# A change to a kernel

A Trainium2 kernel in Tile for eight cores. Each change is traced through the code before it is run; then its result is given, and at the end why.

## The inputs

From the reference program:

~~~python
D_MODEL = 1024
BATCH = 1
SEQ = 256
DEPTH = 2
N_BRANCH = 4
BRANCH_WIDTH = 256
SGU_HEADS = 4
SGU_HEAD_DIM = BRANCH_WIDTH // SGU_HEADS
SGU_CHUNK = 128
CONV_WIDTH = 3
POOL_WINDOWS = (2, 4, 8, 16)
POOL_GROUPS = len(POOL_WINDOWS)
POOL_GROUP_DIM = BRANCH_WIDTH // POOL_GROUPS
GLA_HEADS = 4
GLA_DK = 32
GLA_DV = BRANCH_WIDTH // GLA_HEADS
GLA_RANK = 16
GLA_TAU = 16.0
GLA_CHUNK = 64
D_FF = 2816
N_EXPERTS = 8
TOP_K = 2
EPS = 1e-6
A_COLS = 2 * BRANCH_WIDTH
B_COLS = 3 * BRANCH_WIDTH
C_COLS = BRANCH_WIDTH
D_COLS = 2 * GLA_HEADS * GLA_DK + 2 * GLA_HEADS * GLA_DV + GLA_RANK
G_COLS = N_BRANCH * D_MODEL
IN_COLS = A_COLS + B_COLS + C_COLS + D_COLS + G_COLS
SPLITS = (A_COLS, A_COLS + B_COLS, A_COLS + B_COLS + C_COLS, A_COLS + B_COLS + C_COLS + D_COLS)
N_DENSE = (DEPTH + 1) // 2
N_MOE = DEPTH // 2
kernel_name = "hybrid_gated_multimixer_moe_trunk"
~~~

The reference program's inputs, by name, type and shape, before any split over the cores:

~~~text
x: bfloat16 [1, 256, 1024]
norm_mix: bfloat16 [2, 1024]
w_in: bfloat16 [2, 1024, 6416]
b_gate: bfloat16 [2, 4, 1024]
sgu_w: bfloat16 [2, 4, 128, 128]
sgu_b: bfloat16 [2, 4, 128]
sgu_norm: bfloat16 [2, 256]
conv_w: bfloat16 [2, 3, 256]
conv_b: bfloat16 [2, 256]
pool_w: bfloat16 [2, 4, 64, 64]
pool_scale: bfloat16 [2, 256]
gla_wg2: bfloat16 [2, 16, 128]
gla_bg: bfloat16 [2, 128]
gla_norm: bfloat16 [2, 64]
branch_proj: bfloat16 [2, 4, 256, 1024]
w_out: bfloat16 [2, 1024, 1024]
norm_ffn: bfloat16 [2, 1024]
ffn_w1: bfloat16 [1, 1024, 2816]
ffn_w3: bfloat16 [1, 1024, 2816]
ffn_w2: bfloat16 [1, 2816, 1024]
moe_router: bfloat16 [1, 1024, 8]
moe_w1: bfloat16 [1, 8, 1024, 2816]
moe_w3: bfloat16 [1, 8, 1024, 2816]
moe_w2: bfloat16 [1, 8, 2816, 1024]
final_norm: bfloat16 [1024]
~~~

## The kernel

This version passes the check below. Parts that the changes do not touch are left out, as marked.

~~~python
import ml_dtypes
import numpy as np
import concourse.bass as bass
from concourse import mybir
BF = mybir.dt.bfloat16
HF = mybir.dt.float16
F32 = mybir.dt.float32
ACT = mybir.ActivationFunctionType
OP = mybir.AluOpType
AX = mybir.AxisListType
GROUPS = [list(range(8))]
EPS = 1e-6
SH = ("core_a", "core_b", "hbm")
S, D, F = 256, 1024, 2816
FL = F // 8
CAP = 128
A0, B0, C0, D0, G0 = 0, 512, 1280, 1536, 2320
ET = mybir.EngineType
I32 = mybir.dt.int32
def input_shard_spec():
    return {
        "norm_ffn": (None, SH),
# ... lines 23 to 37 left out
def _tables():
    p = np.arange(128)[:, None]
    f = np.arange(128)[None, :]
    ident = (p == f).astype(np.float32)
    ones = np.ones((128, 128), np.float32)
    upper = (p <= f).astype(np.float32)
    iota = np.broadcast_to(np.arange(256)[None, :], (128, 256))
    rep = (p % 32 == f % 32).astype(np.float32)
    const = np.concatenate([ident, ones, upper, iota, rep], axis=1)
    band = np.zeros((8, 128, 2, 256), np.float32)
    for r in range(8):
# ... lines 49 to 56 left out
def kernel(tc, ins, outs):
    nc = tc.nc
    with tc.manual_schedule(engines={ET.SP, ET.PE, ET.Activation, ET.DVE, ET.Pool}):
        _kernel(tc, nc, ins, outs[0])
def _kernel(tc, nc, ins, out):
# ... lines 62 to 65 left out
    def dep(a, b, sync=False):
        cls = mybir.DependencyClass.Sync if sync else mybir.DependencyClass.NoSync
        tc.add_manual_dep(a.ins, b.ins.name, mybir.DependencyInfo(cls, mybir.DependencyReason.DATA), reason="order")
    def flip(q):
        return q + 1 - (q % 2) * 2
    import contextlib
    with contextlib.ExitStack() as st:
        cpool = st.enter_context(tc.sbuf_pool(name="cpool", bufs=1))
        wpool = st.enter_context(tc.sbuf_pool(name="wpool", bufs=1))
        apool = st.enter_context(tc.sbuf_pool(name="apool", bufs=1))
        tpool = st.enter_context(tc.sbuf_pool(name="tpool", bufs=1))
        tf = st.enter_context(tc.sbuf_pool(name="tf", bufs=12))
        tb = st.enter_context(tc.sbuf_pool(name="tb", bufs=7))
        psum = st.enter_context(tc.psum_pool(name="psum", bufs=8))
        def ps(name, dtype=F32):
            return psum.tile([128, 512 if dtype == F32 else 1024], dtype, name=name, tag="ps")
        def tft(name):
            return tf.tile([128, S], F32, name=name, tag="tf")
        stream = []
        LEAD = 1.8
        def wdma(out_, in_, us, gate=True):
            d = sp.dma_start(out=out_, in_=in_)
            if gate:
                t, j = 0.0, len(stream) - 1
                while j >= 0 and t < LEAD:
                    t += stream[j][1]
                    j -= 1
                if j >= 0:
                    dep(d, stream[j][0], sync=True)
            stream.append((d, us))
            return d
        def load_branch_w(l):
            w = ins["w_in"][l].rearrange("(k p) n -> p k n", p=128)
            wb = wpool.tile([128, 8, 448], BF, name=f"wb{l}", tag="wb")
            pool_e.memset(wb[:, :, 144:160], 0.0)
            def ld(a, z, src, n=None):
                wdma(wb[:, :, a:z], w[:, :, src if n is None else bass.ds(src, n)], 0.73 if z - a > 32 else 0.45, l > 0)
            h, own, oth = pid_s // 2, pid_s * 32, flip(pid_s) * 32
            ld(128, 144, slice(D0 + 768, D0 + 784))
# ... lines 105 to 117 left out
        def load_gate_w(l):
            w = ins["w_in"][l].rearrange("(k p) n -> p k n", p=128)
            wg = wpool.tile([128, 4, 8, 128], BF, name=f"wg{l}", tag="wg")
            for i in range(4):
                for j in range(2):
                    load_small(1)
                    wdma(
                        wg[:, i, 4 * j : 4 * j + 4], w[:, 4 * j : 4 * j + 4, bass.ds(pid_s * 128 + (G0 + i * D), 128)], 0.73
                    )
            return wg
        def load_proj_w(l):
            wp = wpool.tile([128, 8, 128], BF, name=f"wp{l}", tag="wp")
            for i in range(4):
                wdma(wp[32 * i : 32 * i + 32], ins["branch_proj"][l, i].rearrange("(r c) n -> c r n", c=32), 0.36)
            return wp
        def load_out_w(l):
            t = wpool.tile([128, 8, 128], BF, name=f"wo{l}", tag="wo")
            v_ = ins["w_out"][l].rearrange("(k p) n -> p k n", p=128)
            return t, [(t[:, 4 * j : 4 * j + 4], v_[:, 4 * j : 4 * j + 4], 0.73) for j in range(2)]
        x_tok = apool.tile([128, 2, D], BF, name="x_tok", tag="big1")
        const = cpool.tile([128, const_np.shape[1]], HF, name="const")
# ... lines 139 to 142 left out
        pid_g = pool_e.partition_id()
        ident = const[:, 0:128]
        ones = const[:, 128:256]
        upper = const[:, 256:384]
# ... lines 147 to 149 left out
        mh = cpool.tile([128, 2], F32, name="mh")
        dve.memset(mh[:], -0.5)
        warm = cpool.tile([128, 1], F32, name="warm")
        dve.memset(warm[:], 0.0)
        zer = cpool.tile([128, S], F32, name="zer")
        dve.memset(zer[:], 0.0)
        rown = cpool.tile([8, 128], BF, name="rown")
        act.dma_start(out=rown[:], in_=ins["norm_mix"][0].rearrange("(k p) -> k p", p=128))
        rowa = cpool.tile([10, 128], BF, name="rowa")
        rowb = cpool.tile([12, 128], BF, name="rowb")
        rowc = cpool.tile([5, 128], BF, name="rowc")
        wb, wg, wp, wo = [None, None], [None, None], [None, None], [None, None]
        wg2 = cpool.tile([16, 2, 32], BF, name="wg2")
        band = cpool.tile([128, 2, 256], HF, name="band")
        sgw = cpool.tile([128, 2, 128], BF, name="sgw")
        sgb = cpool.tile([1, 2, 128], BF, name="sgb")
        sgn = cpool.tile([128, 2, 32], BF, name="sgn")
        pw = cpool.tile([64, 2, 32], BF, name="pw")
        rt = cpool.tile([128, 8], BF, name="rt")
        oh8 = cpool.tile([128, 8], HF, name="oh8")
        x_own = apool.tile([128, 2, 128], BF, name="x_own")
        wg2r = cpool.tile([16, 2, 4, 32], BF, name="wg2r")
        cx = cpool.tile([128, S + 2], HF, name="cx")
        cs = cpool.tile([128, 2], F32, name="cs")
        halfc = cpool.tile([128, 2, 32], BF, name="halfc")
        ident32 = cpool.tile([128, 128], F32, name="ident32")
        ones32 = cpool.tile([128, 128], F32, name="ones32")
# ... lines 177 to 191 left out
        wb[0] = load_branch_w(0)
        pool_e.tensor_copy(ident32[:], ident)
        pool_e.tensor_copy(wg2r[:], wg2[:].unsqueeze(2).broadcast_to([16, 2, 4, 32]))
        with nc.allow_non_contiguous_dma(reason="small parameter loads"):
# ... lines 196 to 211 left out
        def load_small(n):
            with nc.allow_non_contiguous_dma(reason="small parameter loads"):
                for _ in range(min(n, len(small))):
                    o_, i_ = small.pop(0)
                    sp.dma_start(out=o_, in_=i_)
        sp.dma_start(out=x_own[:], in_=ins["x"][0][:, bass.ds(pid_s * 128, 128)].rearrange("(n p) d -> p n d", p=128))
        wg[0] = load_gate_w(0)
        load_small(100)
        wp[0] = load_proj_w(0)
        zdum = zer[:].bitcast(HF)
        def keep_warm(n):
            p = ps("pdum")
            for _ in range(n):
                pe.matmul(p[:, 0:512], zdum[:, 0:128], zdum[:, 0:512], start=True, stop=True)
        act.activation(warm[:], warm[:], ACT.Softplus)
        keep_warm(8)
        identb = cpool.tile([128, 128], BF, name="identb")
        dve.tensor_copy(identb[:], ident)
        pta = ps("pta", BF)
        pe.transpose(pta[:, 0:8], rown[:], identb[0:8, 0:8])
        g0f = cpool.tile([128, 8], F32, name="g0f")
        dve.tensor_copy(g0f[:], pta[:, 0:8])
        ss0 = cpool.tile([128, 2], F32, name="ss0")
        junk = apool.tile([128, D], BF, name="junk", tag="junk")
        act.activation(junk[:], x_tok[:, 0], ACT.Square, accum_out=ss0[:, 0:1])
        act.activation(junk[:], x_tok[:, 1], ACT.Square, accum_out=ss0[:, 1:2])
        hT = apool.tile([128, 8, S], HF, name="hT0", tag="xa")
        pts = [ps(f"pt{kk}", BF) for kk in range(2)]
# ... lines 240 to 243 left out
        for k in range(8):
            a = (k % 4) * 256
            if k >= 6:
                act.activation(hT[:, k], pts[k // 4][:, a : a + 256], ACT.Copy, scale=g0f[:, k : k + 1])
            else:
                dve.tensor_scalar(hT[:, k], pts[k // 4][:, a : a + 256], g0f[:, k : k + 1], None, OP.mult)
        def make_r(name, ss):
            r = tpool.tile([128, 6], F32, name=f"r_{name}", tag="r4")
            dve.tensor_scalar(r[:, 0:2], ss, 1.0 / D, EPS, OP.mult, OP.add)
            pool_e.tensor_tensor(r[:, 0:2], r[:, 0:2], mh[:], OP.pow)
            dve.tensor_scalar(r[:, 4:6], ss, EPS / D, EPS * EPS, OP.mult, OP.add)
            dg = None
            if name != "f0":
                dg = tft(f"dg_{name}")
                dve.tensor_scalar(dg[:, 0:128], ident32[:], r[:, 0:1], None, OP.mult)
                act.activation(dg[:, 128:256], ident32[:], ACT.Copy, scale=r[:, 1:2])
            dve.tensor_tensor(r[:, 2:4], r[:, 0:2], r[:, 0:2], OP.mult)
            return r, dg
        def make_prb(name, dg):
            p = ps(f"prb_{name}")
            pe.matmul(p[:, 0:S], ones32[:], dg[:], start=True, stop=True)
            return p
        def make_rb(name, p):
            rb = tpool.tile([128, S], F32, name=f"rb_{name}", tag="rb")
            act.copy(rb[:], p[:, 0:S])
            return rb
        class Group:
            def __init__(self, *outs):
                self.outs = outs
                self.block = tc.collective(replica_groups=GROUPS, shared_outs=[o[:] for o in outs], sems=len(outs))
                self.cc = self.block.__enter__()
            def send(self, i, src, pat):
                if pat.startswith("all"):
                    return self.cc.remote_dma_broadcast_einops(
                        self.outs[i][:].rearrange("p r f -> p (r f)"),
                        src[:].rearrange("p r f -> p (r f)"),
                        remote_sem=self.cc.sems[i],
                        rearrange="R p (S f) -> S p (R f)",
                    )
                return self.cc.remote_dma_broadcast_einops(self.outs[i][:], src, remote_sem=self.cc.sems[i], repeat=pat)
            def wait(self, i, inc):
                self.cc.wait_inc(self.cc.sems[i], inc, acquire=[self.outs[i][:]])
                return self.outs[i]
            def allgather(self, i, src):
                return self.wait(i, self.send(i, src, "R p f -> S p R f"))
            def alltoall(self, i, src):
                return self.wait(i, self.send(i, src, "all"))
            def close(self):
                self.block.__exit__(None, None, None)
        def dest(name, tag, f=S, dtype=HF):
            return apool.tile([128, 8, f], dtype, name=name, tag=tag)
        def dest_s(name, w_=1):
            return apool.tile([128, 8, 2, w_], F32, name=f"ssa_{name}", tag=f"ssa{w_}")
        spin = cpool.tile([128, 1], F32, name="spin")
        def norm_exchange(name, gcol, grp, base, route=False, sums_first=False, warmers=8):
            xg = tb.tile([128, S], HF, name=f"xg_{name}", tag="tb")
            dve.tensor_scalar(xg[:], xres[:], pf[:, gcol : gcol + 1], None, OP.mult)
            sq = tb.tile([128, S], BF, name=f"sq_{name}", tag="tb")
            act.activation(sq[:], xres[:], ACT.Square)
            w_ = 9 if route else 1
            p1 = ps(f"pss_{name}")
            p1v = p1[:, 0 : 2 * w_].rearrange("p (n e) -> p n e", n=2)
            if route:
                ptt = ps("pxt", HF)
                for n in range(2):
                    pe.matmul(p1v[:, n, 1:9], xg[:, n * 128 : n * 128 + 128], rt[:], start=True, stop=True)
                for n in range(2):
                    pe.transpose(ptt[:, n * 128 : n * 128 + 128], xg[:, n * 128 : n * 128 + 128], ident)
                xg = tpool.tile([128, 2, 128], HF, name="xtk")
                dve.tensor_copy(xg[:], ptt[:, 0:256].rearrange("p (n f) -> p n f", n=2))
            for n in range(2):
                pe.matmul(p1v[:, n, 0:1], sq[:, n * 128 : n * 128 + 128], ones[:, 0:1], start=True, stop=True)
            keep_warm(warmers)
            ss1 = tpool.tile([128, 2, w_], F32, name=f"ss1_{name}", tag="ss1")
            sums = dve.tensor_copy(ss1[:], p1v)
            pat = "R p n f -> S p n R f" if route else "R p f -> S p R f"
            def send_x():
                return grp.send(base, xg[:], pat)
            def send_s():
                return grp.send(base + 1, ss1[:], "R p n f -> S p R n f")
            if route or sums_first:
# ... lines 325 to 328 left out
                xa = grp.wait(base, i0)
            else:
                i0 = send_x()
                i1 = send_s()
# ... lines 333 to 336 left out
            ss = tpool.tile([128, 2, w_], F32, name=f"ss_{name}", tag="ss")
# ... lines 338 to 341 left out
        scT = cpool.tile([128, 2, S], HF, name="scT")
        sgwT, cdiag = [None, None], [None, None]
        C_G2, C_GG = 2.0 * 0.7978845608028654 * 0.044715, 1.0 / 0.044715
        def prep_bias():
            ptb = ps("ptb", BF)
            pe.transpose(ptb[:, 0:10], rowa[:], identb[0:10, 0:10])
            hbs = cpool.tile([128, 10], F32, name="hbs")
            dve.tensor_scalar(hbs[:, 0:2], ptb[:, 0:2], -1.0, None, OP.mult)
            dve.tensor_scalar(hbs[:, 2:10], ptb[:, 2:10], 0.5, None, OP.mult)
            return hbs
        pf = cpool.tile([128, 17], F32, name="pf")
        def prep_branch():
# ... lines 354 to 358 left out
            cd = cpool.tile([128, 6, 32], BF, name="cdiag")
            dve.tensor_tensor(
                cd[32:64],
                ident[32:64, 32:64].unsqueeze(1).broadcast_to([32, 6, 32]),
                pf[32:64, 2:8].unsqueeze(2).broadcast_to([32, 6, 32]),
                OP.mult,
            )
            t = cpool.tile([128, 2, 128], BF, name="sgwT")
# ... lines 367 to 375 left out
        def prep_gains():
            ptb = ps("ptd", BF)
            pe.transpose(ptb[:, 0:5], rowc[:], identb[0:5, 0:5])
            dve.tensor_copy(pf[:, 12:17], ptb[:, 0:5])
        hbs = xres = None
        def mixer(l, hT, r, dg, grp):
            nonlocal hbs, xres
            b, g = wb[l], wg[l]
            def tgroup(name, lhs, m):
                p = ps(name)
                for k in range(8):
                    pe.matmul(p[0:m, 0:S], lhs(k), hT[:, k], start=(k == 0), stop=(k == 7))
                return p
            y = apool.tile([128, S], HF, name=f"y{l}", tag="y")
            sg = apool.tile([128, 4, S], HF, name=f"sg{l}", tag="sg")
# ... lines 391 to 397 left out
            kq = tb.tile([128, S], HF, name=f"kq{l}", tag="tb")
            if l:
                rb = make_rb(f"m{l}", prb)
            act.copy(kq[64:128], p4[64:128, 0:S])
            if not l:
                rb = make_rb(f"m{l}", prb)
            glr = tpool.tile([16, S], HF, name=f"glr{l}", tag="glr")
# ... lines 405 to 408 left out
            for j in range(2):
                a = 64 + 32 * j
                pkq.append(ps(f"pkq{l}_{j}"))
                pe.matmul(pkq[j][:, 0:S], rep4[a : a + 32], kq[a : a + 32], start=True, stop=True, tile_position=(a, 0))
            pk, pq = pkq
            pv = ps(f"pv{l}")
            pvv = pv[:, 0:384].rearrange("p (n c) -> p n c", n=2)
            def pv_mm(n):
                for k in range(8):
                    pe.matmul(
                        pvv[:, n], hT[:, k, n * 128 : n * 128 + 128], b[:, k, 256:448], start=(k == 0), stop=(k == 7)
                    )
            pv_mm(0)
            pg = ps(f"pg{l}")
            pe.matmul(pg[:, 0:S], wg2r[:, l].rearrange("p a c -> p (a c)"), glr[:], start=True, stop=True)
            spl = tft(f"spl{l}")
            act.activation(spl[:], pg[:, 0:S], ACT.Softplus, scale=-1.0, bias=hbs[:, l : l + 1])
            act.activation(warm[:], warm[:], ACT.Tanh)
            pv_mm(1)
# ... lines 428 to 433 left out
            e1 = tft(f"e1{l}")
            act.activation(e1[:], cum[:], ACT.Exp, scale=1.0 / 16, bias=cs[:, 0:1])
            e2 = tft(f"e2{l}")
            act.activation(e2[:], cum[:], ACT.Exp, scale=-1.0 / 16, bias=cs[:, 1:2])
            vz = tpool.tile([128, 2, 128], HF, name=f"vz{l}", tag="vz")
            for n in range(2):
                dve.tensor_scalar(vz[:, n], pvv[:, n, 0:128], r[:, n : n + 1], None, OP.mult)
            v = vz[:, :, 0:64]
            vq = tpool.tile([128, 2, 64], F32, name=f"vq{l}", tag="vq")
# ... lines 443 to 447 left out
            gv = tpool.tile([128, 2, 64], HF, name=f"gv{l}", tag="gv")
            for n in range(2):
                act.activation(gv[:, n], pvv[:, n, 128:192], ACT.Copy, scale=r[:, 2 + n : 3 + n])
            if l == 0:
                pool_e.tensor_tensor(sgn[:], sgn[:], halfc[:], OP.mult)
            dve.scalar_tensor_tensor(vq[:], vq[:], C_GG, v, OP.add, OP.mult)
            act.activation(vq[:], vq[:], ACT.Tanh, scale=C_G2 / 2)
            if l == 0:
                prep_branch()
# ... lines 457 to 459 left out
            v2 = tpool.tile([128, 2, 64], F32, name=f"v2{l}", tag="v2")
            dve.scalar_tensor_tensor(v2[:], vq[:], 1.0, v, OP.add, OP.mult)
            nv = tpool.tile([128, 2], F32, name=f"nv{l}", tag="nv")
            nrm = tpool.tile([128, 2], F32, name=f"nrm{l}", tag="nrm")
            jk = tpool.tile([128, 64], F32, name=f"jk{l}", tag="jk")
            uq = tft(f"uq{l}")
            def gate_mm(i):
                return tgroup(f"pgate{l}_{i}", lambda k: g[:, i, k], 128)
            def gate_part(i, p, ks):
                for k in ks:
                    pe.matmul(p[:, 0:S], g[:, i, k], hT[:, k], start=(k == 0), stop=(k == 7))
            def gate_ev(i, p):
                gs = tft(f"gs{l}_{i}")
                dve.tensor_tensor(gs[:], p[:, 0:S], rb[:], OP.mult)
                c = 2 + 4 * l + i
                act.activation(sg[:, i], gs[:], ACT.Tanh, scale=0.5, bias=hbs[:, c : c + 1])
            pg0 = gate_mm(0)
            pcs = []
            for n in range(4):
                pc = ps(f"pc{l}_{n}")
                pcs.append(pc)
                for s_ in range(n // 2 + 1):
                    m_ = 64 if n % 2 == 0 and s_ == n // 2 else 128
                    pe.matmul(
                        pc[0:m_, s_ * 64 : s_ * 64 + 64],
                        khat[32 * n : 32 * n + 32, s_ * 128 : s_ * 128 + m_],
                        qdec[32 * n : 32 * n + 32, 64 * n : 64 * n + 64],
                        start=True,
                        stop=True,
                        tile_position=(32 * n, 0),
                    )
            dve.tensor_tensor(scT[0:64, 0, 0:64], pcs[0][0:64, 0:64], upper[0:64, 0:64], OP.mult)
            dve.tensor_tensor(scT[:, 0, 64:128], pcs[1][:, 0:64], upper[:, 64:128], OP.mult)
            act.copy(scT[:, 0, 128:192], pcs[2][:, 0:64])
            for n in range(2):
                act.activation(jk[:], v2[:, n], ACT.Square, accum_out=nv[:, n : n + 1])
# ... lines 496 to 502 left out
            th = tft(f"th{l}")
            act.activation(th[:], p1s[:], ACT.Tanh, scale=0.5)
            pg1 = ps(f"pgate{l}_1")
            gate_part(1, pg1, range(4))
            pm = ps(f"pm{l}")
            for n in range(2):
                pe.matmul(pm[0:32, n * 128 : n * 128 + 128], ones[0:1, 0:32], sgb[:, l], start=(n == 0), stop=False)
            po = ps(f"po{l}")
            pe.matmul(po[:, 0:64], scT[:, 0, 0:128], gv[:, 0], start=True, stop=True)
            pe.matmul(po[:, 64:128], scT[:, 0, 128:256], gv[:, 0], start=True, stop=False)
            pe.matmul(po[:, 64:128], scT[:, 1, 128:256], gv[:, 1], start=False, stop=True)
            for n in range(2):
                act.activation(jk[:], po[:, n * 64 : n * 64 + 64], ACT.Square, accum_out=nrm[:, n : n + 1])
            dve.scalar_tensor_tensor(uq[0:32], uq[0:32], C_GG, p1s[0:32], OP.add, OP.mult)
            dve.scalar_tensor_tensor(nrm[:], nrm[:], 1.0 / 64, r[:, 4:6], OP.mult, OP.add)
            pool_e.tensor_tensor(nrm[:], nrm[:], mh[:], OP.pow)
            act.activation(th[0:32], uq[0:32], ACT.Tanh, scale=C_G2 / 2)
            pcv = ps(f"pcv{l}")
            for i in range(3):
# ... lines 522 to 528 left out
            pl = tpool.tile([64, S], HF, name=f"pl{l}", tag="pl")
            act.copy(pl[:], pp[0:64, 0:S])
            vn = tpool.tile([128, 2, 32], HF, name=f"vn{l}", tag="vn")
            for n in range(2):
                dve.scalar_tensor_tensor(vn[:, n], v2[:, n, 0:32], nv[:, n : n + 1], sgn[:, l], OP.mult, OP.mult)
            dve.scalar_tensor_tensor(y[32:64], pcv[32:64, 0:S], pf[32:64, l : l + 1], p1s[64:96], OP.add, OP.mult)
            for n in range(2):
                pe.matmul(pm[0:32, n * 128 : n * 128 + 128], vn[:, n], sgwT[l], start=False, stop=(n == 1))
            ur = tft(f"ur{l}")
            dve.scalar_tensor_tensor(ur[:], th[:], 1.0, p1s[:], OP.add, OP.mult)
            on = tpool.tile([128, 2, 32], HF, name=f"on{l}", tag="on")
            for n in range(2):
                act.activation(on[:, n], po[:, n * 64 : n * 64 + 32], ACT.Copy, scale=nrm[:, n : n + 1])
            gate_part(1, pg1, range(6, 7))
            pp2 = ps(f"pp2{l}")
            pe.matmul(pp2[64:96, 0:S], pw[:, l], pl[:], start=True, stop=True, tile_position=(0, 64))
            gate_part(1, pg1, range(7, 8))
            pg2 = ps(f"pgate{l}_2")
            gate_part(2, pg2, range(2))
            po2 = ps(f"po2{l}")
            for n in range(2):
                pe.matmul(po2[96:128, n * 128 : n * 128 + 128], on[:, n], ident, start=True, stop=True, tile_position=(0, 96))
            act.activation(y[64:96], pp2[64:96, 0:S], ACT.Copy, scale=pf[64:96, 8 + l : 9 + l])
            dve.tensor_scalar(ur[96:128], ur[96:128], pf[96:128, 10 + l : 11 + l], 0.5, OP.mult, OP.mult)
            dve.scalar_tensor_tensor(y[0:32], pm[0:32, 0:S], UFAC, ur[0:32], OP.mult, OP.mult)
# ... lines 554 to 575 left out
            mm = [tb.tile([128, S], HF, name=f"m{l}_{i}", tag="tb") for i in range(4)]
            for i in range(2, 4):
                act.copy(mm[i][:], pj[i][:, 0:S])
            for i in range(2):
                dve.scalar_tensor_tensor(mm[i][:], sg[:, i], 1.0, pj[i][:, 0:S], OP.add, OP.mult)
# ... lines 581 to 584 left out
            mg = tb.tile([128, S], HF, name=f"mg{l}", tag="tb")
# ... lines 586 to 588 left out
            if l == 0:
                xres = apool.tile([128, S], F32, name="xres")
                pt = ps("ptx", BF)
                for n in range(2):
                    pe.transpose(pt[:, n * 128 : n * 128 + 128], x_own[:, n], identb[:])
                act.copy(xres[:], pt[:, 0:256])
                prep_gains()
            keep_warm(8)
            pd = ps("pdum")
            for _ in range(10):
                pe.matmul(pd[:, 0:S], zdum[:, 0:128], mg[:], start=True, stop=True)
            ma = grp.allgather(1, mg[:])
            pw_ = ps(f"pwo{l}")
            for rr in range(8):
                pe.matmul(pw_[:, 0:S], wo[l][:, rr], ma[:, rr], start=(rr == 0), stop=(rr == 7))
            dve.scalar_tensor_tensor(xres[:], pw_[:, 0:S], 0.5, xres[:], OP.mult, OP.add)
        UFAC = 0.5
        w1 = wpool.tile([128, 8, FL], BF, name="w1", tag="fw1")
        w3 = wpool.tile([128, 8, FL], BF, name="w3", tag="fw3")
# ... lines 608 to 614 left out
        w2r = wpool.tile([128, 3, D], BF, name="w2r", tag="fw2")
# ... lines 616 to 618 left out
        def fload(n):
            for _ in range(min(n, len(fq))):
                wdma(*fq.pop(0))
        mw1 = wpool.tile([128, 8, F], BF, name="mw1")
        mw3 = wpool.tile([128, 8, F], BF, name="mw3")
# ... lines 624 to 634 left out
        def mload(n, after=None):
            for _ in range(min(n, len(mlist))):
                d = wdma(*mlist.pop(0))
                if after is not None:
                    dep(d, after, sync=True)
                    after = None
        r0, dg0 = make_r("x", ss0[:])
# ... lines 642 to 652 left out
        wb[1] = load_branch_w(1)
        grp = Group(dest("ya0", "ya"), dest("ma0", "ma"), dest("xa_f0", "big1"), dest_s("f0"))
        mixer(0, hT, r0, dg0, grp)
        xa, _, r, dg = norm_exchange("f0", 14, grp, 2, warmers=5)
        grp = Group(dest("fin", "ya"), dest("xa_m1", "xa"), dest_s("m1"))
        rh = tpool.tile([128, 4], F32, name="rh")
        dve.tensor_scalar(rh[:], r[:, 0:4], 0.5, None, OP.mult)
        def ffn_mm(n, w):
            p = ps("pff")
            for k in range(8):
                pe.matmul(p[:, 0:FL], xa[:, k, n * 128 : n * 128 + 128], w[:, k], start=(k == 0), stop=(k == 7))
            return p
        fth = apool.tile([128, 2, FL], F32, name="fth", tag="ma")
        fav = apool.tile([128, 2, FL], HF, name="fav", tag="junk")
        favt = apool.tile([128, 2, 3, 128], HF, name="favt", tag="sg")
        def ffn_u(n, pa):
            th = fth[:, n]
            act.activation(th, pa[:, 0:FL], ACT.Tanh, scale=rh[:, n : n + 1])
            dve.scalar_tensor_tensor(th, th, 1.0, pa[:, 0:FL], OP.add, OP.mult)
            return th
        def ffn_v(n, u, pb_):
            av = fav[:, n]
            dve.scalar_tensor_tensor(av, u, rh[:, 2 + n : 3 + n], pb_[:, 0:FL], OP.mult, OP.mult)
            return av
        def ffn_t(n, av):
            p = ps(f"pav{n}", HF)
            for i, m in pieces:
                pe.transpose(p[0:m, i * 128 : i * 128 + 128], av[:, i * 128 : i * 128 + m], ident)
            t = favt[:, n]
            dve.tensor_copy(t[:, 0:2], p[:, 0:256].rearrange("p (i t) -> p i t", i=2))
            act.copy(t[0:96, 2], p[0:96, 256:384])
            return t
        def ffn_out(n, t, ds_):
            for d in ds_:
                for i, m in pieces:
                    a = (d % 2) * 256 + n * 128
                    pe.matmul(
                        pfs[d // 2][:, a : a + 128],
                        w2r[0:m, i, d * 128 : d * 128 + 128],
                        t[0:m, i],
                        start=(n == 0 and i == 0 and d % 2 == 0),
                        stop=(n == 1 and i == 2 and d % 2 == 1),
                    )
        pa0, pb0 = ffn_mm(0, w1), ffn_mm(0, w3)
# ... lines 697 to 708 left out
        fpart = apool.tile([128, 8, S], HF, name="fpart", tag="big2")
        for q in range(4):
            for a, z in ((0, 2),) if q < 3 else ((0, 1), (1, 2)):
                o_ = fpart[:, 2 * q + a : 2 * q + z]
                i_ = pfs[q][:, a * 256 : z * 256].rearrange("p (a t) -> p a t", t=256)
                if (q + a) % 2 == 0:
                    act.copy(o_, i_)
                else:
                    dve.tensor_copy(o_, i_)
        wg[1] = load_gate_w(1)
        wp[1] = load_proj_w(1)
        wo[1], wol = load_out_w(1)
        wdma(*wol[0])
        mlist.insert(0, wol[1])
        fin = grp.alltoall(0, fpart)
        act.activation(warm[:], warm[:], ACT.Softplus)
        keep_warm(8)
        po = ps("pffn")
        for rr in range(8):
            pe.matmul(po[:, 0:S], ident, fin[:, rr], start=(rr == 0), stop=(rr == 7))
        dve.tensor_tensor(xres[:], xres[:], po[:, 0:S], OP.add)
        xa, sums, r, dg = norm_exchange("m1", 13, grp, 1, sums_first=True)
        grp = Group(
            dest("ya1", "ya"),
            dest("ma1", "ma"),
            apool.tile([128, 2, 8, 128], HF, name="xta", tag="big1"),
            dest_s("f1", 9),
        )
        mload(13, sums)
        mixer(1, xa, r, dg, grp)
        xta, lgs, sums = norm_exchange("f1", 15, grp, 2, route=True, warmers=0)
        pos_p = ps("ppos")
        banks = [ps(f"pe{i}") for i in range(6)]
        def zero(i):
            pe.matmul(banks[i][:, 0:512], zdum[:, 0:128], zdum[:, 0:512], start=True, stop=True)
        for i in range(6):
            zero(i)
        mload(100, sums)
        mw2 = []
        for i, t in enumerate(("mw2_0", "mw2_1", "fw1", "fw3", "fw2", "wb", "mw2_6", "wg")):
            a, z = (i * 3, min(22, i * 3 + 3)) if t != "mw2_6" else (18, 20)
            if t == "wg":
                a, z = 20, 22
            t = wpool.tile([128, z - a, D], BF, name=f"mw2_{i}", tag=t)
            step = 1 if i == 7 else 2
            for q in range(0, z - a, step):
                n = min(step, z - a - q)
                wdma(t[:, q : q + n], m2v[:, a + q : a + q + n], 0.74 * n)
            mw2 += [t[:, q] for q in range(z - a)]
        rs = tpool.tile([128, 2], F32, name="rs")
        dve.tensor_scalar(rs[:], lgs[:, :, 0], 1.0 / D, EPS, OP.mult, OP.add)
        pool_e.tensor_tensor(rs[:], rs[:], mh[:], OP.pow)
        grp = Group(apool.tile([CAP, 8, 128], HF, name="pr_all", tag="ya"))
        lg = lgs[:, :, 1:9]
        lgm = tpool.tile([128, 2, 8], F32, name="lgm")
        dve.tensor_tensor(lgm[:], lg, oh8[:].unsqueeze(1).broadcast_to([128, 2, 8]), OP.mult)
        own = tpool.tile([128, 2], F32, name="own")
        dve.tensor_reduce(own[:], lgm[:], AX.X, OP.add)
        top = tpool.tile([128, 2, 8], F32, name="top")
        wk = tpool.tile([128, 2, 9], F32, name="wk")
        cmb = tpool.tile([128, 2], F32, name="cmb")
        msk = tpool.tile([128, 2], F32, name="msk")
        mskb = tpool.tile([128, 2], HF, name="mskb")
        for n in range(2):
            dve.max(top[:, n], lg[:, n, 0:8])
        dve.tensor_tensor(msk[:], own[:], top[:, :, 1], OP.is_ge)
        dve.tensor_copy(mskb[:], msk[:])
        pe.matmul(pos_p[:, 2:3], ones, mskb[:, 0:1], start=True, stop=False)
        pe.matmul(pos_p[:, 2:3], ones, mskb[:, 1:2], start=False, stop=True)
        pe.matmul(pos_p[:, 0:1], upper, mskb[:, 0:1], start=True, stop=True)
        pe.matmul(pos_p[:, 1:2], ones, mskb[:, 0:1], start=True, stop=False)
        pe.matmul(pos_p[:, 1:2], upper, mskb[:, 1:2], start=False, stop=True)
        pos = tpool.tile([128, 2], F32, name="pos")
        dve.tensor_scalar(pos[:], pos_p[:, 0:2], -1.0, None, OP.add)
        sr = tpool.tile([128, 2, CAP], HF, name="sr")
        sc = tpool.tile([128, 2, CAP], HF, name="sc")
        rm = tpool.tile([128, 2], F32, name="rm")
        dve.tensor_tensor(rm[:], rs[:, 0:2], msk[:], OP.mult)
        def one_hot(out_, p_, w_):
            for n in range(2):
                dve.tensor_scalar(out_[:, n], iota[:, 0:CAP], p_[:, n : n + 1], w_[:, n : n + 1], OP.is_equal, OP.mult)
        one_hot(sr, pos, rm)
        cnt = tpool.tile([128, 1], I32, name="cnt")
        dve.tensor_scalar(cnt[:, 0:1], pos_p[:, 2:3], 1.0, float(CAP), OP.max, OP.min)
        ncol = pe.value_load(cnt[0:1, 0:1], min_val=1, max_val=CAP)
        shape = pe.shape_register(0)
        pe.move_shape([shape], [[(1, ncol)]])
        he = apool.tile([128, 8, CAP], BF, name="he", tag="junk")
        xtf = xta[:].rearrange("p n r f -> p n (r f)")
        def gather(sel):
            for k4 in range(4):
                pge = banks[k4][:, 256 : 256 + 2 * CAP]
                for a in range(2):
                    k = k4 * 2 + a
                    for n in range(2):
                        pe.matmul(
                            pge[:, a * CAP : a * CAP + CAP],
                            xtf[:, n, k * 128 : k * 128 + 128],
                            sel[:, n],
                            start=(n == 0),
                            stop=(n == 1),
                        )
                o_ = he[:, k4 * 2 : k4 * 2 + 2]
                i_ = pge.rearrange("p (a c) -> p a c", a=2)
                if k4 % 2 == 0:
                    dve.tensor_copy(o_, i_)
                else:
                    act.copy(o_, i_)
        gather(sr)
        msk8 = tpool.tile([128, 2, 8], F32, name="msk8")
        mskb8 = tpool.tile([128, 2, 8], HF, name="mskb8")
        pos8 = tpool.tile([128, 2, 8], F32, name="pos8")
        most = tpool.tile([128, 1], I32, name="most")
        sc8 = apool.tile([128, 8, 2, CAP], HF, name="sc8", tag="xa")
        cT8 = apool.tile([CAP, 8, S], HF, name="cT8", tag="big2")
        pos8_p = ps("ppos8")
        p8 = pos8_p[:, 0:24].rearrange("p (n e) -> p n e", n=3)
        def weights(step):
            if step == 0:
                dve.tensor_tensor(wk[:, :, 0:8], lg, top[:, :, 0:1].broadcast_to([128, 2, 8]), OP.subtract)
                dve.tensor_tensor(wk[:, :, 8:9], top[:, :, 1:2], top[:, :, 0:1], OP.subtract)
                dve.tensor_tensor(wk[:], wk[:], rs[:].unsqueeze(2).broadcast_to([128, 2, 9]), OP.mult)
                act.activation(wk[:], wk[:], ACT.Exp)
                dve.tensor_tensor(msk8[:], lg, top[:, :, 1:2].broadcast_to([128, 2, 8]), OP.is_ge)
                dve.tensor_copy(mskb8[:], msk8[:])
            elif step == 1:
                pe.matmul(p8[:, 0], upper, mskb8[:, 0], start=True, stop=False)
                pe.matmul(p8[:, 1], ones, mskb8[:, 0], start=False, stop=False)
                pe.matmul(p8[:, 1], upper, mskb8[:, 1], start=False, stop=False)
                for n in range(2):
                    pe.matmul(p8[:, 2], ones, mskb8[:, n], start=False, stop=(n == 1))
            elif step == 2:
                dve.tensor_scalar(pos8[:], p8[:, 0:2], -1.0, None, OP.add)
                dve.tensor_reduce(most[:], p8[:, 2], AX.X, OP.max)
                dve.tensor_scalar(wk[:, :, 8:9], wk[:, :, 8:9], 1.0, None, OP.add)
                dve.reciprocal(wk[:, :, 8:9], wk[:, :, 8:9])
                dve.tensor_tensor(wk[:, :, 0:8], wk[:, :, 0:8], wk[:, :, 8:9].broadcast_to([128, 2, 8]), OP.mult)
                dve.tensor_tensor(wk[:, :, 0:8], wk[:, :, 0:8], msk8[:], OP.mult)
                dve.tensor_tensor(lgm[:], wk[:, :, 0:8], oh8[:].unsqueeze(1).broadcast_to([128, 2, 8]), OP.mult)
                dve.tensor_reduce(cmb[:], lgm[:], AX.X, OP.add)
            else:
                for e in range(8):
                    for n in range(2):
                        dve.tensor_scalar(
                            sc8[:, e, n],
                            iota[:, 0:CAP],
                            pos8[:, n, e : e + 1],
                            wk[:, n, e : e + 1],
                            OP.is_equal,
                            OP.mult,
                        )
        cT = tpool.tile([CAP, S], HF, name="cT")
        def combine_matrix(cT_, sc_):
            pct = ps("pct", HF)
            for n in range(2):
                pe.transpose(pct[0:CAP, n * 128 : n * 128 + 128], sc_[:, n], ident)
            act.activation(cT_, pct[0:CAP, 0:S], ACT.Copy, scale=0.5)
        ae0 = apool.tile([128, 16, CAP], HF, name="ae0", tag="hT")
        ae1 = apool.tile([128, 6, CAP], HF, name="ae1")
        ae = [ae0[:, i] if i < 16 else ae1[:, i - 16] for i in range(22)]
        ye = apool.tile([CAP, 8, 128], HF, name="ye", tag="sg")
        def hidden(w1_, w3_, ae_, pa, pb_, counted):
            for p, w in ((pa, w1_), (pb_, w3_)):
                for k in range(8):
                    o_, i_ = p[:, 0:CAP], he[:, k]
                    if counted:
                        o_, i_ = o_.shape_from_register(shape), i_.shape_from_register(shape)
                    pe.matmul(o_, w(k), i_, start=(k == 0), stop=(k == 7))
            sl = tpool.tile([128, CAP], F32, name="esl", tag=f"esl{hidden.turn % 2}")
            hidden.turn += 1
            act.activation(sl[:], pa[:, 0:CAP], ACT.Tanh, scale=0.5)
            dve.scalar_tensor_tensor(sl[:], sl[:], 1.0, pa[:, 0:CAP], OP.add, OP.mult)
            dve.tensor_tensor(ae_, sl[:], pb_[:, 0:CAP], OP.mult)
        hidden.turn = 0
        def up(py, js):
            for i, j in js:
                pe.matmul(py[j][0:CAP, 0:512], ae[i], mw2[i][:, j * 512 : j * 512 + 512], start=(i == 0), stop=(i == 21))
        def ye_out(py, ye):
            for q in range(4):
                o_ = ye[q // 2][:, q % 2 * 2 : q % 2 * 2 + 2]
                i_ = py[q // 2][0:CAP, q % 2 * 256 : q % 2 * 256 + 256].rearrange("p (r f) -> p r f", r=2)
                if q % 2 == 0:
                    dve.tensor_copy(o_, i_)
                else:
                    act.copy(o_, i_)
        def scatter(part, ye):
            for m2 in range(4):
                pq = ps(f"psc{m2}")
                for a in range(2):
                    pe.matmul(pq[:, a * 256 : a * 256 + 256], ye[m2 // 2][:, m2 % 2 * 2 + a], cT[:], start=True, stop=True)
                o_ = part[:, m2 * 2 : m2 * 2 + 2]
                i_ = pq[:, 0:512].rearrange("p (a t) -> p a t", a=2)
                if m2 % 2 == 0:
                    dve.tensor_copy(o_, i_)
                else:
                    act.copy(o_, i_)
        for i in range(22):
            cols = slice(i * 128, i * 128 + 128)
            hidden(
                lambda k: mw1[:, k, cols], lambda k: mw3[:, k, cols], ae[i], banks[2 * ((i + 1) % 3)], banks[2 * ((i + 1) % 3) + 1], True
            )
            if i in (3, 4, 6, 21):
                weights({3: 0, 4: 1, 6: 2, 21: 3}[i])
        py = [ps("py0"), ps("py1")]
        for i in range(22):
            up(py, [(i, j) for j in range(2)])
            if 8 <= i < 16:
                combine_matrix(cT8[:, i - 8], sc8[:, i - 8])
        ye_out(py, [ye[:, 0:4], ye[:, 4:8]])
        pr_all = grp.alltoall(0, ye)
        grp.close()
        total = nc.values_load(most[0:1, 0:1], min_val=0, max_val=S)
        for q in range(1, -(-S // CAP)):
            with tc.If(total > q * CAP):
                dve.tensor_scalar(pos[:], pos[:], -float(CAP), None, OP.add)
                one_hot(sr, pos, rm)
                one_hot(sc, pos, cmb)
                combine_matrix(cT[:], sc)
                banks[:] = [ps(f"pge{i}") for i in range(4)]
                gather(sr)
                aeb = apool.tile([128, 16, CAP], HF, name=f"aeb{q}", tag="hT")
                for t, n0, n1 in ((aeb, 0, 16), (ae1, 16, 22)):
                    with tc.For_i(n0, n1) as i:
                        hidden(
                            lambda k: mw1[:, k, bass.ds(i * 128, 128)],
                            lambda k: mw3[:, k, bass.ds(i * 128, 128)],
                            t[:, bass.ds(i - n0, 1)].rearrange("p o c -> p (o c)"),
                            ps("pe0"),
                            ps("pe1"),
                            False,
                        )
                ae[0:16] = [aeb[:, i] for i in range(16)]
                pyb = [ps("pyb0"), ps("pyb1")]
                up(pyb, [(i, j) for i in range(22) for j in range(2)])
                yeb = [tf.tile([CAP, 4, 128], HF, name=f"yeb{q}_{j}", tag="tf") for j in range(2)]
                ye_out(pyb, yeb)
                part = apool.tile([128, 8, S], HF, name=f"part{q}", tag="xa")
                scatter(part, yeb)
                grp = Group(dest(f"pm_all{q}", "hT"))
                pm_all = grp.alltoall(0, part)
                grp.close()
                pf_ = ps("pmore")
                for e in range(8):
                    pe.matmul(pf_[:, 0:S], ident, pm_all[:, e], start=(e == 0), stop=(e == 7))
                dve.tensor_tensor(xres[:], xres[:], pf_[:, 0:S], OP.add)
        grp = Group(
            dest("pa0", "ma", 128),
            dest("pa1", "xa", 128),
            dest_s("fin"),
        )
        pf_ = ps("pfin")
        for e in range(8):
            pe.matmul(pf_[:, 0:S], pr_all[:, e], cT8[:, e], start=(e == 0), stop=(e == 7))
        dve.tensor_tensor(xres[:], xres[:], pf_[:, 0:S], OP.add)
        xg = tb.tile([128, S], HF, name="xgf", tag="tb")
        dve.tensor_scalar(xg[:], xres[:], pf[:, 16:17], None, OP.mult)
        sq = tb.tile([128, S], BF, name="sqf", tag="tb")
        act.activation(sq[:], xres[:], ACT.Square)
        pss = ps("pssf")
        for n in range(2):
            pe.matmul(pss[:, n : n + 1], sq[:, n * 128 : n * 128 + 128], ones[:, 0:1], start=True, stop=True)
        ptx = ps("ptf", HF)
        for n in range(2):
            pe.transpose(ptx[:, n * 128 : n * 128 + 128], xg[:, n * 128 : n * 128 + 128], ident)
        pays = tpool.tile([128, 2, 1], F32, name="pays")
        act.copy(pays[:, :, 0], pss[:, 0:2])
        pay = tb.tile([128, 2, 128], HF, name="pay", tag="tb")
        for n in range(2):
            dve.tensor_copy(pay[:, n], ptx[:, n * 128 : n * 128 + 128])
        i2 = grp.send(2, pays[:], "R p n f -> S p R n f")
        ix = [grp.send(n, pay[:, n], "R p f -> S p R f") for n in range(2)]
        ssa = grp.wait(2, i2)
        ssf = tpool.tile([128, 2], F32, name="ssf")
        dve.tensor_reduce(ssf[:], ssa[:, :, :, 0].rearrange("p r n -> p n r"), AX.X, OP.add)
        rf = tpool.tile([128, 2], F32, name="rf")
        dve.tensor_scalar(rf[:], ssf[:], 1.0 / D, EPS, OP.mult, OP.add)
        pool_e.tensor_tensor(rf[:], rf[:], mh[:], OP.pow)
        ot = apool.tile([128, 2, 8, 128], BF, name="ot", tag="big1")
        for n in range(2):
            pa = grp.wait(n, ix[n])
            dve.tensor_scalar(ot[:, n, 0:4], pa[:, 0:4], rf[:, n : n + 1], None, OP.mult)
            act.activation(ot[:, n, 4:8], pa[:, 4:8], ACT.Copy, scale=rf[:, n : n + 1])
            if n == 0:
                pool_e.memset(spin[:], 0.0)
        grp.close()
        for n in range(2):
            (sp if n == 0 else act).dma_start(
                out=out[0, n * 128 : n * 128 + 128, :], in_=ot[:, n].rearrange("p r f -> p (r f)")
            )
~~~

## The check

Each version is built for the chip and then run in the instruction-level simulator with its race detector on. The run must end, and the outputs must be finite and agree with the reference within bounds. A version can fail by a data race, a semaphore race, a deadlock, NaN or inf, wrong values, a read of memory that it has not written, or a refusal by the build. The simulator fills memory that was never written with NaN and refuses most reads of bytes that still belong to an earlier tile. Tile gives a tile its slot at its first write; tiles of one tag take their slots in the order in which the code first writes them, while other ready work may be reordered; a deadlock over slots is found when the kernel is built.

## Change 1, to the kernel above

~~~diff
--- before.py
+++ after.py
@@ -750,7 +750,7 @@
             if t == "wg":
                 a, z = 20, 22
             t = wpool.tile([128, z - a, D], BF, name=f"mw2_{i}", tag=t)
-            step = 1 if i == 7 else 2
+            step = 1 if i >= 6 else 2
             for q in range(0, z - a, step):
                 n = min(step, z - a - q)
                 wdma(t[:, q : q + n], m2v[:, a + q : a + q + n], 0.74 * n)
@@ -863,8 +863,8 @@
             for n in range(2):
                 pe.transpose(pct[0:CAP, n * 128 : n * 128 + 128], sc_[:, n], ident)
             act.activation(cT_, pct[0:CAP, 0:S], ACT.Copy, scale=0.5)
-        ae0 = apool.tile([128, 16, CAP], HF, name="ae0", tag="hT")
-        ae1 = apool.tile([128, 6, CAP], HF, name="ae1")
+        ae0 = apool.tile([128, 16, CAP], BF, name="ae0", tag="hT")
+        ae1 = apool.tile([128, 6, CAP], BF, name="ae1")
         ae = [ae0[:, i] if i < 16 else ae1[:, i - 16] for i in range(22)]
         ye = apool.tile([CAP, 8, 128], HF, name="ye", tag="sg")
         def hidden(w1_, w3_, ae_, pa, pb_, counted):
@@ -880,17 +880,12 @@
             dve.scalar_tensor_tensor(sl[:], sl[:], 1.0, pa[:, 0:CAP], OP.add, OP.mult)
             dve.tensor_tensor(ae_, sl[:], pb_[:, 0:CAP], OP.mult)
         hidden.turn = 0
-        def up(py, js):
+        def up(py, js, first=0):
             for i, j in js:
-                pe.matmul(py[j][0:CAP, 0:512], ae[i], mw2[i][:, j * 512 : j * 512 + 512], start=(i == 0), stop=(i == 21))
+                pe.matmul(py[j][0:CAP, 0:512], ae[i], mw2[i][:, j * 512 : j * 512 + 512], start=(i == first), stop=(i == 21))
         def ye_out(py, ye):
-            for q in range(4):
-                o_ = ye[q // 2][:, q % 2 * 2 : q % 2 * 2 + 2]
-                i_ = py[q // 2][0:CAP, q % 2 * 256 : q % 2 * 256 + 256].rearrange("p (r f) -> p r f", r=2)
-                if q % 2 == 0:
-                    dve.tensor_copy(o_, i_)
-                else:
-                    act.copy(o_, i_)
+            dve.tensor_copy(ye[0], py[0][0:CAP, 0:512].rearrange("p (r f) -> p r f", r=4))
+            act.copy(ye[1], py[1][0:CAP, 0:512].rearrange("p (r f) -> p r f", r=4))
         def scatter(part, ye):
             for m2 in range(4):
                 pq = ps(f"psc{m2}")
@@ -909,13 +904,30 @@
             )
             if i in (3, 4, 6, 21):
                 weights({3: 0, 4: 1, 6: 2, 21: 3}[i])
+        NT = 16
+        yt = [ps("yt0"), ps("yt1")]
+        for p in yt:
+            pe.matmul(p[:, 0:512], zdum[:, 0:128], zdum[:, 0:512], start=True, stop=False)
+        for i in range(NT):
+            for m in range(8):
+                o_ = yt[m // 4][:, m % 4 * CAP : m % 4 * CAP + CAP].shape_from_register(shape)
+                i_ = ae[i].shape_from_register(shape)
+                pe.matmul(o_, mw2[i][:, m * 128 : m * 128 + 128], i_, start=False, stop=(i == NT - 1 and m % 4 == 3))
+        yts = apool.tile([128, 8, CAP], HF, name="yts", tag="ma")
+        dve.tensor_copy(yts[:, 0:4], yt[0][:, 0 : 4 * CAP].rearrange("p (m c) -> p m c", m=4))
+        act.copy(yts[:, 4:8], yt[1][:, 0 : 4 * CAP].rearrange("p (m c) -> p m c", m=4))
         py = [ps("py0"), ps("py1")]
-        for i in range(22):
-            up(py, [(i, j) for j in range(2)])
-            if 8 <= i < 16:
-                combine_matrix(cT8[:, i - 8], sc8[:, i - 8])
+        for i in range(NT, 22):
+            up(py, [(i, j) for j in range(2)], NT)
+            if i == NT + 2:
+                for m in range(8):
+                    pe.matmul(
+                        py[m // 4][0:CAP, m % 4 * 128 : m % 4 * 128 + 128], yts[:, m], ident, start=False, stop=False
+                    )
         ye_out(py, [ye[:, 0:4], ye[:, 4:8]])
         pr_all = grp.alltoall(0, ye)
+        for e in range(8):
+            combine_matrix(cT8[:, e], sc8[:, e])
         grp.close()
         total = nc.values_load(most[0:1, 0:1], min_val=0, max_val=S)
         for q in range(1, -(-S // CAP)):
@@ -926,7 +938,7 @@
                 combine_matrix(cT[:], sc)
                 banks[:] = [ps(f"pge{i}") for i in range(4)]
                 gather(sr)
-                aeb = apool.tile([128, 16, CAP], HF, name=f"aeb{q}", tag="hT")
+                aeb = apool.tile([128, 16, CAP], BF, name=f"aeb{q}", tag="hT")
                 for t, n0, n1 in ((aeb, 0, 16), (ae1, 16, 22)):
                     with tc.For_i(n0, n1) as i:
                         hidden(
@@ -956,6 +968,7 @@
             dest("pa1", "xa", 128),
             dest_s("fin"),
         )
+        keep_warm(4)
         pf_ = ps("pfin")
         for e in range(8):
             pe.matmul(pf_[:, 0:S], pr_all[:, e], cT8[:, e], start=(e == 0), stop=(e == 7))
@@ -986,8 +999,8 @@
         ot = apool.tile([128, 2, 8, 128], BF, name="ot", tag="big1")
         for n in range(2):
             pa = grp.wait(n, ix[n])
-            dve.tensor_scalar(ot[:, n, 0:4], pa[:, 0:4], rf[:, n : n + 1], None, OP.mult)
-            act.activation(ot[:, n, 4:8], pa[:, 4:8], ACT.Copy, scale=rf[:, n : n + 1])
+            dve.tensor_scalar(ot[:, n, 0:6], pa[:, 0:6], rf[:, n : n + 1], None, OP.mult)
+            act.activation(ot[:, n, 6:8], pa[:, 6:8], ACT.Copy, scale=rf[:, n : n + 1])
             if n == 0:
                 pool_e.memset(spin[:], 0.0)
         grp.close()
~~~

### Trace

1. The hunks, in order.
 - The `mw2` loop: `step` is 1 for i = 6 as well, so tag "mw2_6" gets two one-row DMAs.
 - `ae0` (tag "hT") and `ae1` become BF; the later `aeb` does too.
 - `up` gains `first=0`, and `start` is `i == first`.
 - `ye_out` makes two 512-column copies, one on DVE and one on ACT, in place of four.
 - New block: `yt0`, `yt1` (tag "ps"), and `yts` [128, 8, 128] HF (tag "ma"). Expert rows 0..15 go through `yt`, rows 16..21 through `py`.
 - The eight `combine_matrix(cT8...)` calls move after `grp.alltoall(0, ye)`.
 - `keep_warm(4)` is added before `pfin`.
 - The final scaling is split 6/2 between DVE and ACT in place of 4/4.

2. `mw2` loads. For i = 6, a, z = 18, 20, so q = 0 and 1 with n = 1; `t[:, 0:1]` comes from `m2v[:, 18:19]` and `t[:, 1:2]` from row 19. For i = 7, a, z = 20, 22 and nothing changes. `mw2 +=` still appends 3·6 + 2 + 2 = 22 rows in order. Coverage is whole.

3. Dtypes. `ae` was HF against BF `mw2`; both are now BF. Two bytes per element remain, so the "hT" slot and `ae1` keep their sizes. `hidden` writes `ae_` with `dve.tensor_tensor` into SBUF, and a BF output there is legal. The DVE computes in FP32 internally, so each `ae` value takes one bf16 rounding, about 0.2–0.4 %, much as `he` and the BF weights already do. The check's bounds are not printed, but this is not a coarser format than the surrounding one.

4. New `yt` matmuls. First trip, i = 0, m = 0: stationary `mw2[0][:, 0:128]`, moving `ae[0]` cut to `ncol` columns, output `yt[0][:, 0:128]` cut to `ncol`. Middle, i = 7, m = 5: output `yt[1][:, 128:256]`. Last, i = 15, m = 7: output `yt[1][:, 384:512]`, stop True. Each output is 128 partitions by at most 128 fp32, inside one 2 KiB bank.
 The product is yt[d, c] = Σ mw2[f, 128m + d]·ae[f, c], which is the transposed expert output.

5. Do several regions of one bank clash in their flags? Before the loop, `pe.matmul(p[:, 0:512], zdum[:, 0:128], zdum[:, 0:512], start=True, stop=False)` clears the bank's bits, writes zeros and sets all 512 columns on all four quadrants. The Trainium skill's PSUM page states that a matmul without `first_mm` adds where the bit is set. Every later `yt` matmul has `start=False`, so nothing clears another region's sums. The last one in `yt[0]` is i = 15, m = 3, in `yt[1]` m = 7; both stop. A stop on one subregion also ends the `pm` bank (n = 1 only), and `last_mm` has no effect on the sums.

6. Are columns from `ncol` to 127 of `yt` written before the full-width copies read them? With ncol = 40, the counted matmuls touch 0..39 of each 128 block. Columns 40..127 hold the zeros of the matmul in step 5. Both copies read 4·128 = 512 written columns. `ae[i]` itself is written over the whole CAP by `hidden`, and the counted read uses a prefix. No unwritten byte is read. `zdum` is `zer`, memset at the start.

7. The register shape. `pe.move_shape([shape], [[(1, ncol)]])` is one free dimension; `ae[i]` and a 128-column slice of `yt` are each [128, 128], as `he[:, k]` and `p[:, 0:CAP]` are in `hidden`. The static start offset of the slice is separate from its shape. The register is on the PE and is not moved again.

8. Turning `yt` back. `yts[:, m]` is [d, c] HF; with `ident` as moving operand the result is yts[:, m].T, i.e. [c, d], at columns 128(m % 4) of `py[m // 4]`. m = 0 lands in `py[0]` 0..127, m = 5 in `py[1]` 128..255, m = 7 in 384..511. `up` uses `mw2` columns j·512, the same layout.
 Flags: i = 16 starts both banks over 512 columns, i = 17 and 18 add, then the eight transposing matmuls add with `start=False`, then i = 19..21 add, and i = 21 stops. Rows 0..15 and 16..21 are each counted once.

9. Order around `yts`. DVE writes `yts[:, 0:4]`, ACT writes `yts[:, 4:8]`; these are disjoint, and from different banks (`yt[0]`, `yt[1]`). PE's read of `yts[:, m]` is a tracked dependency on both. The "ma" slot held `ma1`, last read by the `pw_` matmuls of mixer 1. A 2 KiB tile fits a slot of 8·256·2 = 4 KiB. The next holder is `pa0`, declared in a Group after the If blocks; its remote writes come after `yts`'s last reader at i = 18 through the slot's ordering.

10. PSUM slots, bufs = 8: `ppos`, `pe0..5` and `ppos8` make 8. `yt0` and `yt1` can take `ppos` and `ppos8`, whose last readers are the `cnt`/`pos` computations and weights step 2 at i = 6. `py0` and `py1` take released `pe` banks; the last `hidden` (i = 21) uses banks 2 and 3, and its readers sit ahead of `py` in the code. `pct` ×8 rotates over the rest. Every wanted slot waits on earlier code only, so there is no cycle.

11. Moved combine. `sc8` is written by weights step 3 at i = 21, before; the next "xa" holder (`part{q}` or `pa1`) comes after. `cT8` is read only at `pfin`. `pct` is a single-tile transpose in HF of HF, as before. Nothing in `ye` or the exchange needs `cT8`, so its later place takes no wait away.

12. `ye_out`. Main call: `ye[:, 0:4]` is [128, 4, 128], and the source is `py[0]` 0:512 viewed r = 4. `py0` goes to DVE, `py1` to ACT, different banks. In the overflow path `yeb[0]` is a whole tile passed without `[:]`, shape [CAP, 4, 128]. Shapes match; whether a bare tile is taken as an operand is builder behaviour that no printed line decides. `up(pyb, ...)` there uses `first=0`, and `aeb` matches `ae1`'s BF.

13. Remaining places. `keep_warm(4)` takes its own "pdum" tile. The final split covers 0..5 on DVE and 6..7 on ACT, all eight r, in disjoint parts of `ot`. No gap.

14. The riskiest new access is the full-width read of `yt` after counted writes, closed by the zeroing `pe.matmul(p[:, 0:512], ... start=True, stop=False)`. The bare `yeb` operand is the leftover doubt, and bf16 rounding of `ae` a smaller one. A pass is expected.

Verdict before the run: it passes the check (chance of passing: 83 in 100).

### Result

The version passed the check.

## Why change 1 passed

A near version deadlocked:

~~~text
concourse.bass_interp.DeadlockException: Deadlock detected!
Tile yts_1910 (needed by I-1911, InstTensorCopy from kernel.py::917) is waiting for a slot of tag 'junk' of pool 'apool' (bufs=1); all of that tag's slots are held by he_1271.
If the tiles on a line above must be live at the same time, raise bufs= for their tag or give some of them another tag.
Core 0, ins I-1921, InstMatmult from kernel.py::924 deadlocked waiting for instruction I-1911, InstTensorCopy from kernel.py::917 to complete in instruction I-1921
Core 0, ins I-1922, InstMatmult from kernel.py::924 deadlocked waiting for instruction I-1911, InstTensorCopy from kernel.py::917 to complete in instruction I-1922
[cut]
~~~

From that version to this one:

~~~diff
--- before.py
+++ after.py
@@ -913,6 +913,6 @@
                 o_ = yt[m // 4][:, m % 4 * CAP : m % 4 * CAP + CAP].shape_from_register(shape)
                 i_ = ae[i].shape_from_register(shape)
-                pe.matmul(o_, mw2[i][:, m * 128 : m * 128 + 128], i_, start=False, stop=(i == NT - 1))
-        yts = apool.tile([128, 8, CAP], HF, name="yts", tag="junk")
+                pe.matmul(o_, mw2[i][:, m * 128 : m * 128 + 128], i_, start=False, stop=(i == NT - 1 and m % 4 == 3))
+        yts = apool.tile([128, 8, CAP], HF, name="yts", tag="ma")
         dve.tensor_copy(yts[:, 0:4], yt[0][:, 0 : 4 * CAP].rearrange("p (m c) -> p m c", m=4))
         act.copy(yts[:, 4:8], yt[1][:, 0 : 4 * CAP].rearrange("p (m c) -> p m c", m=4))
~~~

The riskiest spot is the new `yts` in a one-buffer pool. It is first written after row 15 of the expert loop, and a slot is given at first write, so the tag's previous holder must have no access left that can only come after that write.

`tag="ma"` meets this. `ma1` was last read by the `pw_` matmuls of `mixer(1, ...)`, far earlier. The next holder, `pa0`, is declared after the overflow arm (S = 256 and CAP = 128 give only q = 1), and `yts` is last read at i = 18. `yts` needs 8·128·2 = 2048 bytes; `dest("ma1", "ma")` already makes the slot 4096.

The near version wrote `tag="junk"`, held by `he`. The message names exactly that: `yts_1910`, needed by I-1911, waits for tag 'junk' (bufs=1), held by `he_1271`; I-1921 and I-1922 then wait for I-1911. `he` is not finished there. Inside `tc.If(total > q * CAP)`, `gather(sr)` writes `he` again and `hidden` reads it, both later in the code than `yts`. The message does not name those accesses, but they are the only accesses of `he` after `yts` in the code, and a tile is released only after all of its accessors, so they keep the slot.

The rule, slot at first write and release only after every accessor, comes from Tile; the message shows only the slot that is held. The other differing line, `stop=`, cannot hold a slot. That near deadlock came in building, so no chip was involved.

The trace in hindsight. The forecast was right. Step 9 decided it: it named `ma1` as the previous holder of "ma", its last readers, the `pw_` matmuls, and `pa0` as the next. The recount agrees: 8·128·2 = 2048 bytes in a slot of 8·256·2 = 4096, last read at NT + 2 = 18. Steps 5 and 6 close the PSUM risk with the zeroing matmul, and step 10's 1 + 6 + 1 = 8 slots and banks 2 and 3 for i = 21 hold. The pass settles step 12's open doubt: the build takes a bare `yeb` tile as an operand. It also settles step 3's rounding doubt for the test's inputs. Whether an overflow arm was executed is not printed.

To carry over. When a new tile borrows the tag of a one-buffer pool, find the last access of the tag's current holder in the whole code, including conditional arms after the new tile's first write; size and lifetime in the main path alone do not decide it.
